# Hybrid layer: stick-breaking attention, spatial gating unit, squared-ReLU feed-forward

A Trainium2 kernel in Tile, and a series of changes to it. Each change is traced through the code, then its result is given.

Every matmul except the one into `rp` has its fp32 operands split into a float32r high part and a float32r remainder, and `mm3` accumulates three products in PSUM. `by_token` and `by_column` stream weight chunks through `wpool`, accumulate into four `ps_acc` banks and hand each to an evacuation function. Between chunks `step()` runs one queued piece of other work from `behind`, such as attention heads, layer norm or group mixing; attention and mixing use `ps_aux` banks. Most SBUF data lies in 80 slots of 2 KiB per partition under the single tag `slot`. Tile orders the engines through tracked reads and writes, and a slot is reused after the last access to its tile.

## The reference

~~~python
import jax, jax.numpy as jnp
from jax import lax
import numpy as np
D_MODEL = 2048
BATCH = 1
SEQ = 512
DEPTH = 1
CHUNK = 64
Q_BLOCK = 128
SB_HEADS = 8
SB_HEAD_DIM = 128
SB_WIDTH = SB_HEADS * SB_HEAD_DIM
SGU_GROUPS = 8
SGU_GROUP_DIM = 128
SGU_WIDTH = SGU_GROUPS * SGU_GROUP_DIM
SGU_LEN = 128
D_FF = 4 * D_MODEL
IN_COLS = 3 * SB_WIDTH + 2 * SGU_WIDTH + 2 * D_MODEL
EPS = 1e-6
kernel_name = "hybrid_stickbreak_sgu_block"
def rms_norm(x, g):
    xf = x.astype(jnp.float32)
    y = xf * lax.rsqrt(jnp.mean(xf * xf, axis=-1, keepdims=True) + EPS)
    return (y * g.astype(jnp.float32)).astype(x.dtype)
def layer_norm(x, g, b):
    xf = x.astype(jnp.float32)
    mu = jnp.mean(xf, axis=-1, keepdims=True)
    xc = xf - mu
    y = xc * lax.rsqrt(jnp.mean(xc * xc, axis=-1, keepdims=True) + EPS)
    return (y * g.astype(jnp.float32) + b.astype(jnp.float32)).astype(x.dtype)
def stick_breaking_attention(q, k, v):
    seq = q.shape[2]
    scale = SB_HEAD_DIM ** -0.5
    outs = []
    for blk in range(seq // Q_BLOCK):
        q0 = blk * Q_BLOCK
        kend = q0 + Q_BLOCK
        qb = q[:, :, q0:kend].astype(jnp.float32)
        kb = k[:, :, :kend].astype(jnp.float32)
        vb = v[:, :, :kend]
        z = jnp.einsum('bhtd,bhsd->bhts', qb, kb) * scale
        t_idx = q0 + jnp.arange(Q_BLOCK)[:, None]
        s_idx = jnp.arange(kend)[None, :]
        past = s_idx < t_idx
        log_keep = jnp.where(past, jax.nn.log_sigmoid(-z), 0.0)
        tail = lax.cumsum(log_keep, axis=3, reverse=True) - log_keep
        log_a = jax.nn.log_sigmoid(z) + tail
        a = jnp.where(past, jnp.exp(log_a), 0.0)
        outs.append(jnp.einsum('bhts,bhsd->bhtd', a.astype(v.dtype), vb))
    return jnp.concatenate(outs, axis=2)
def spatial_gating(u, v, ln_g, ln_b, w_s, b_s):
    bsz, seq, _ = v.shape
    v = layer_norm(v, ln_g, ln_b)
    vc = v.reshape(bsz, seq // SGU_LEN, SGU_LEN, SGU_GROUPS, SGU_GROUP_DIM)
    pos = jnp.arange(SGU_LEN)
    mask = (pos[None, :] // CHUNK) <= (pos[:, None] // CHUNK)
    w = jnp.where(mask[None], w_s, jnp.zeros_like(w_s))
    mixed = jnp.einsum('gij,bcjgd->bcigd', w, vc) + b_s.T[:, :, None]
    return u * mixed.reshape(bsz, seq, SGU_WIDTH)
def setup_inputs(seed: int = 0) -> dict:
    key = jax.random.key(seed)
    ks = jax.random.split(key, 16)
    f32 = jnp.float32
    nrm = lambda k, shape, s: jax.random.normal(k, shape, f32) * s
    return {
        "x": nrm(ks[0], (BATCH, SEQ, D_MODEL), 1.0),
        "g_mix": 1.0 + nrm(ks[1], (DEPTH, D_MODEL), 0.05),
        "w_in": nrm(ks[2], (DEPTH, D_MODEL, IN_COLS), D_MODEL ** -0.5),
        "g_q": 1.0 + nrm(ks[3], (DEPTH, SB_HEADS, SB_HEAD_DIM), 0.05),
        "g_k": 1.0 + nrm(ks[4], (DEPTH, SB_HEADS, SB_HEAD_DIM), 0.05),
        "sgu_ln_g": 1.0 + nrm(ks[5], (DEPTH, SGU_WIDTH), 0.05),
        "sgu_ln_b": nrm(ks[6], (DEPTH, SGU_WIDTH), 0.02),
        "w_spatial": nrm(ks[7], (DEPTH, SGU_GROUPS, SGU_LEN, SGU_LEN), SGU_LEN ** -0.5),
        "b_spatial": 1.0 + nrm(ks[8], (DEPTH, SGU_GROUPS, SGU_LEN), 0.05),
        "w_oa": nrm(ks[9], (DEPTH, SB_WIDTH, D_MODEL), SB_WIDTH ** -0.5),
        "w_ob": nrm(ks[10], (DEPTH, SGU_WIDTH, D_MODEL), SGU_WIDTH ** -0.5),
        "w_out": nrm(ks[11], (DEPTH, D_MODEL, D_MODEL), D_MODEL ** -0.5),
        "g_ff": 1.0 + nrm(ks[12], (DEPTH, D_MODEL), 0.05),
        "w_ff1": nrm(ks[13], (DEPTH, D_MODEL, D_FF), D_MODEL ** -0.5),
        "w_ff2": nrm(ks[14], (DEPTH, D_FF, D_MODEL), D_FF ** -0.5),
    }
def reference(x, g_mix, w_in, g_q, g_k, sgu_ln_g, sgu_ln_b, w_spatial, b_spatial,
              w_oa, w_ob, w_out, g_ff, w_ff1, w_ff2):
    bsz, seq, _ = x.shape
    splits = [SB_WIDTH, 2 * SB_WIDTH, 3 * SB_WIDTH,
              3 * SB_WIDTH + SGU_WIDTH, 3 * SB_WIDTH + 2 * SGU_WIDTH,
              3 * SB_WIDTH + 2 * SGU_WIDTH + D_MODEL]
    for l in range(DEPTH):
        h = rms_norm(x, g_mix[l])
        proj = h @ w_in[l]
        q, k, v_sb, u, v_sg, gate_a, gate_b = jnp.split(proj, splits, axis=-1)
        q = rms_norm(q.reshape(bsz, seq, SB_HEADS, SB_HEAD_DIM), g_q[l])
        k = rms_norm(k.reshape(bsz, seq, SB_HEADS, SB_HEAD_DIM), g_k[l])
        v_sb = v_sb.reshape(bsz, seq, SB_HEADS, SB_HEAD_DIM)
        o = stick_breaking_attention(q.transpose(0, 2, 1, 3), k.transpose(0, 2, 1, 3),
                                     v_sb.transpose(0, 2, 1, 3))
        y_a = o.transpose(0, 2, 1, 3).reshape(bsz, seq, SB_WIDTH) @ w_oa[l]
        u = jax.nn.gelu(u, approximate=False)
        v_sg = jax.nn.gelu(v_sg, approximate=False)
        s = spatial_gating(u, v_sg, sgu_ln_g[l], sgu_ln_b[l], w_spatial[l], b_spatial[l])
        y_b = s @ w_ob[l]
        merged = jax.nn.sigmoid(gate_a) * y_a + jax.nn.sigmoid(gate_b) * y_b
        x = x + merged @ w_out[l]
        h2 = rms_norm(x, g_ff[l])
        x = x + jnp.square(jax.nn.relu(h2 @ w_ff1[l])) @ w_ff2[l]
    return x
_drawn_inputs = setup_inputs
def setup_inputs(seed=0):
    import zlib
    import numpy as np
    out = dict(_drawn_inputs(seed))
    spreads = {}
    factors = {'g_q': 7.947, 'g_k': 7.617, 'sgu_ln_g': 3.799, 'sgu_ln_b': 8.0, 'b_spatial': 3.626}
    for name, (base, spread) in spreads.items():
        noise = np.random.default_rng([zlib.crc32(name.encode()), seed]).standard_normal(out[name].shape)
        drawn = base * np.exp(spread * noise) if base else spread * noise
        out[name] = __import__('jax').numpy.asarray(drawn.astype(out[name].dtype))
    for name, factor in factors.items():
        out[name] = (out[name] * factor).astype(out[name].dtype)
    return out
~~~

## The kernel

This version passes the check below.

~~~python
import collections
from contextlib import ExitStack
import concourse.bass as bass
import concourse.tile as tile
from concourse import mybir
from concourse.masks import make_identity
from concourse._compat import with_exitstack
F32 = mybir.dt.float32
F32R = mybir.dt.float32r
AF = mybir.ActivationFunctionType
ALU = mybir.AluOpType
AX = mybir.AxisListType
P = 128
D = 2048
S = 512
NTB = S // P
KT = D // P
HEADS = 8
SBW = 1024
SGW = 1024
GROUPS = 8
DFF = 4 * D
EPS = 1e-6
CK = 2
W = 512
@with_exitstack
def tile_hybrid_layer(ctx: ExitStack, tc: tile.TileContext, x, g_mix, w_in, g_q, g_k, ln_g, ln_b,
                      w_sp, b_sp, w_oa, w_ob, w_out, g_ff, w_ff1, w_ff2, out):
    nc = tc.nc
    const = ctx.enter_context(tc.tile_pool(name="const", bufs=1))
    wpool = ctx.enter_context(tc.tile_pool(name="wpool", bufs=3))
    small = ctx.enter_context(tc.tile_pool(name="small", bufs=8))
    slots = ctx.enter_context(tc.tile_pool(name="slots", bufs=80))
    ps_acc = ctx.enter_context(tc.tile_pool(name="ps_acc", bufs=5, space=bass.MemoryType.PSUM))
    ps_aux = ctx.enter_context(tc.tile_pool(name="ps_aux", bufs=3, space=bass.MemoryType.PSUM))
    def slot(name, dt=F32):
        return slots.tile([P, 512], dt, name=name, tag="slot")
    def acc(name):
        return ps_acc.tile([P, 512], F32, name=name, tag="acc")
    def aux(name):
        return ps_aux.tile([P, 512], F32, name=name, tag="aux")
    def tiny(n, name):
        return small.tile([P, n], F32, name=name, tag=f"tiny{n}")
    def f32(ap):
        return ap.bitcast(F32)
    def mm3(o, lh, rh, start, stop):
        nc.tensor.matmul(o, lhsT=lh[0], rhs=rh[0], start=start, stop=False)
        nc.tensor.matmul(o, lhsT=lh[0], rhs=rh[1], start=False, stop=False)
        nc.tensor.matmul(o, lhsT=lh[1], rhs=rh[0], start=False, stop=stop)
    state = {"load": None}
    behind = collections.deque()
    def step():
        if behind:
            behind.popleft()()
    def flush():
        while behind:
            step()
    def weight(wap, kt, c0):
        raw = wpool.tile([P, CK, W], F32, name="w_raw", tag="w_raw", bufs=3)
        state["load"] = nc.sync.dma_start(
            out=raw, in_=wap[kt * P:(kt + CK) * P, c0:c0 + W].rearrange("(k p) c -> p k c", p=P))
        hi = wpool.tile([P, CK, W], F32R, name="w_hi", tag="w_hi", bufs=3)
        nc.scalar.copy(out=hi, in_=raw)
        lo = wpool.tile([P, CK, W], F32R, name="w_lo", tag="w_lo", bufs=3)
        nc.vector.tensor_tensor(out=lo, in0=raw, in1=f32(hi), op=ALU.subtract)
        return hi, lo
    def split(src, name, scale=None):
        hi, lo = slot(name + "_hi", F32R), slot(name + "_lo", F32R)
        split_to(hi, lo, src, scale)
        return hi, lo
    def split_to(hi, lo, src, scale=None):
        if scale is None:
            nc.scalar.copy(out=hi, in_=src)
            nc.vector.tensor_tensor(out=lo, in0=src, in1=f32(hi), op=ALU.subtract)
        else:
            nc.scalar.activation(out=hi, in_=src, func=AF.Copy, scale=scale)
            nc.vector.scalar_tensor_tensor(out=lo, in0=src, scalar=scale, in1=f32(hi),
                                           op0=ALU.mult, op1=ALU.subtract)
    def by_token(wap, c0, lhs, nk, evac, name):
        o = [acc(name) for _ in range(NTB)]
        for kt in range(0, nk, CK):
            hi, lo = weight(wap, kt, c0)
            for tb in range(NTB):
                for k in range(CK):
                    a = [part[:, tb * P:(tb + 1) * P] for part in lhs(kt + k)]
                    mm3(o[tb], a, (hi[:, k, :], lo[:, k, :]), kt + k == 0, kt + k == nk - 1)
            step()
        for tb in range(NTB):
            evac(tb, o[tb])
    def by_column(wap, c0, rhs, nk, evac, name):
        o = [acc(name) for _ in range(W // P)]
        for kt in range(0, nk, CK):
            hi, lo = weight(wap, kt, c0)
            for c in range(W // P):
                for k in range(CK):
                    a = [part[:, k, c * P:(c + 1) * P] for part in (hi, lo)]
                    mm3(o[c], a, rhs(kt + k), kt + k == 0, kt + k == nk - 1)
            step()
        for c in range(W // P):
            evac(c, o[c])
    ident = const.tile([P, P], F32, name="ident")
    make_identity(nc, ident)
    ones = const.tile([P, P], F32, name="ones")
    nc.gpsimd.memset(ones, 1.0)
    past = const.tile([P, P], F32, name="past")
    nc.gpsimd.memset(past, 1.0)
    nc.gpsimd.affine_select(out=past, in_=past, compare_op=ALU.is_gt, fill=0.0, base=0,
                            pattern=[[-1, P]], channel_multiplier=1)
    later = const.tile([P, P], F32, name="later")
    nc.gpsimd.memset(later, 0.0)
    nc.gpsimd.affine_select(out=later, in_=later, compare_op=ALU.is_gt,
                            fill=1.0, base=0, pattern=[[-1, P]], channel_multiplier=1)
    mhalf = const.tile([P, 4], F32, name="mhalf")
    nc.gpsimd.memset(mhalf, -0.5)
    def rsqrt(ms, n, name):
        r = tiny(n, name)
        nc.gpsimd.tensor_tensor(out=r, in0=ms, in1=mhalf[:, :n], op=ALU.pow)
        return r
    xq = {}
    def load_x(q):
        for tb in range(NTB):
            t = slot("xq")
            nc.sync.dma_start(out=t, in_=x[tb * P:(tb + 1) * P, q * 512:(q + 1) * 512])
            xq[tb, q] = t
    load_x(0)
    gains = const.tile([48, P], F32, name="gains")
    nc.sync.dma_start(out=gains[0:16, :], in_=g_mix.rearrange("o (k p) -> (o k) p", p=P))
    nc.sync.dma_start(out=gains[16:32, :], in_=g_ff.rearrange("o (k p) -> (o k) p", p=P))
    nc.sync.dma_start(out=gains[32:40, :], in_=g_q[0])
    nc.sync.dma_start(out=gains[40:48, :], in_=g_k[0])
    gp = aux("gp")
    nc.tensor.transpose(out=gp[:, :48], in_=gains, identity=ident[:48, :48])
    gT = const.tile([P, 48], F32, name="gT")
    nc.vector.tensor_copy(out=gT, in_=gp[:, :48])
    hT = []
    def load_h(q):
        for kt in range(4 * q, 4 * q + 4):
            t = aux("xT")
            for tb in range(NTB):
                c = (kt % 4) * P
                nc.tensor.transpose(out=t[:, tb * P:(tb + 1) * P], in_=xq[tb, q][:, c:c + P],
                                    identity=ident)
            hT.append(split(t, "hT", gT[:, kt:kt + 1]))
    def hT_of(k):
        if k == len(hT):
            load_h(k // 4)
        return hT[k]
    ss = const.tile([P, NTB, 4], F32, name="ss")
    rstd = const.tile([P, NTB], F32, name="rstd")
    rstd_b = const.tile([P, S], F32, name="rstd_b")
    def scale_of_x():
        for q in range(4):
            for tb in range(NTB):
                sq = slot("sq")
                nc.scalar.activation(out=sq, in_=xq[tb, q], func=AF.Square,
                                     accum_out=ss[:, tb, q:q + 1])
        ms = tiny(4, "ms")
        nc.vector.tensor_reduce(out=ms, in_=ss, axis=AX.X, op=ALU.add)
        nc.vector.tensor_scalar(out=ms, in0=ms, scalar1=1.0 / D, scalar2=EPS, op0=ALU.mult, op1=ALU.add)
        nc.gpsimd.tensor_tensor(out=rstd, in0=ms, in1=mhalf, op=ALU.pow)
        rp = aux("rp")
        for tb in range(NTB):
            dg = slot("dg")
            nc.vector.tensor_scalar(out=dg[:, :P], in0=ident, scalar1=rstd[:, tb:tb + 1], scalar2=None,
                                    op0=ALU.mult)
            nc.tensor.matmul(rp[:, tb * P:(tb + 1) * P], lhsT=ones, rhs=dg[:, :P], start=True, stop=True)
        nc.vector.tensor_copy(out=rstd_b, in_=rp)
    behind.extend([lambda: load_x(1), lambda: None, lambda: load_x(2), lambda: None,
                   lambda: load_x(3), lambda: None, scale_of_x])
    win = w_in[0]
    oT = [None] * HEADS
    scale = float(P) ** -0.5
    def heads_of(c0, g0, half, name):
        n, parts = [], []
        def evac(tb, o):
            raw = slot(name + "_raw")
            nc.scalar.activation(out=raw, in_=o, func=AF.Copy, scale=rstd[:, tb:tb + 1])
            sq = slot("sq")
            nc.gpsimd.tensor_tensor(out=sq, in0=raw, in1=raw, op=ALU.mult)
            m = tiny(4, "m")
            nc.vector.tensor_reduce(out=m, in_=sq.rearrange("p (h d) -> p h d", d=P), axis=AX.X,
                                    op=ALU.add)
            nc.vector.tensor_scalar(out=m, in0=m, scalar1=1.0 / P, scalar2=EPS, op0=ALU.mult,
                                    op1=ALU.add)
            r = rsqrt(m, 4, "r")
            raw3 = raw.rearrange("p (h d) -> p h d", d=P)
            nc.vector.tensor_tensor(out=raw3, in0=raw3, in1=r.unsqueeze(2).to_broadcast([P, 4, P]),
                                    op=ALU.mult)
            n.append(raw)
        by_token(win, c0 + half * W, hT_of, KT, evac, name)
        def head(h):
            t = aux(name + "T")
            for tb in range(NTB):
                nc.tensor.transpose(out=t[:, tb * P:(tb + 1) * P], in_=n[tb][:, h * P:(h + 1) * P],
                                    identity=ident)
            g = g0 + half * 4 + h
            parts.append(split(t, name + "T", gT[:, g:g + 1]))
        behind.extend([lambda h=h: head(h) for h in range(4)])
        return parts
    def attention(half, qT, kT, v):
        a, aT = {}, {}
        def weights(h):
            room = {0: ("a", 384), 1: ("b", 0), 2: ("a", 0), 3: ("c", 0)}
            beta = {k: slot("beta") for k in "abc"}
            for tb in (3, 2, 1, 0):
                n = (tb + 1) * P
                key, c = room[tb]
                z = aux("z")
                mm3(z[:, :n], [q[:, tb * P:n] for q in qT[h]], [k[:, :n] for k in kT[h]], True, True)
                b = beta[key][:, c:c + n]
                keep = slot("keep")
                nc.scalar.activation(out=keep[:, :n], in_=z[:, :n], func=AF.Sigmoid, scale=-scale)
                nc.scalar.activation(out=b, in_=z[:, :n], func=AF.Sigmoid, scale=scale)
                nc.vector.tensor_tensor(out=keep[:, n - P:n], in0=keep[:, n - P:n], in1=later, op=ALU.max)
                rest = small.tile([P, S + 1], F32, name="rest", tag="rest", bufs=2)
                nc.gpsimd.memset(rest[:, n:n + 1], 1.0)
                nc.vector.tensor_tensor_scan(out=rest[:, :n][:, ::-1], data0=keep[:, :n][:, ::-1],
                                             data1=keep[:, :n][:, ::-1], initial=1.0,
                                             op0=ALU.mult, op1=ALU.min)
                nc.gpsimd.tensor_tensor(out=b[:, n - P:], in0=b[:, n - P:], in1=past, op=ALU.mult)
                nc.vector.tensor_tensor(out=b, in0=b, in1=rest[:, 1:n + 1], op=ALU.mult)
                a[h, tb] = b
        def turn(h):
            hi = {k: slot("aT_hi", F32R) for k in "abc"}
            lo = {k: slot("aT_lo", F32R) for k in "abc"}
            for sb in range(NTB):
                t = aux("aT")
                for tb in range(sb, NTB):
                    nc.tensor.transpose(out=t[:, tb * P:(tb + 1) * P],
                                        in_=a[h, tb][:, sb * P:(sb + 1) * P], identity=ident)
                key, c = {0: ("a", 0), 1: ("b", 0), 2: ("c", 0), 3: ("b", 384)}[sb]
                n = S - sb * P
                parts = hi[key][:, c:c + n], lo[key][:, c:c + n]
                split_to(*parts, t[:, sb * P:])
                aT[h, sb] = parts
        def product(h):
            o = aux("o")
            for sb in range(NTB):
                mm3(o[:, sb * P:], [p[:, h * P:(h + 1) * P] for p in v[sb]], aT[h, sb],
                    sb == 0, sb == NTB - 1)
            oT[half * 4 + h] = split(o, "oT")
        steps = []
        for h in range(4):
            steps.append([lambda h=h: weights(h)])
            steps.append(([lambda h=h: product(h - 1)] if h else []) + [lambda h=h: turn(h)])
        steps.append([lambda: product(3)])
        return [lambda fs=fs: [f() for f in fs] for fs in steps]
    for half in range(2):
        qT = heads_of(0, 32, half, "q")
        kT = heads_of(SBW, 40, half, "k")
        v = []
        by_token(win, 2 * SBW + half * W, hT_of, KT,
                 lambda tb, o, v=v: v.append(split(o, "v", rstd[:, tb:tb + 1])), "v")
        behind.extend(attention(half, qT, kT, v))
    def gate(c0, name):
        g = []
        def evac(c, o):
            s = slot(name)
            nc.vector.tensor_tensor(out=s, in0=o, in1=rstd_b, op=ALU.mult)
            nc.scalar.activation(out=s, in_=s, func=AF.Sigmoid)
            g.append(s)
        by_column(win, c0, hT_of, KT, evac, name)
        return g
    GA = 3 * SBW + 2 * SGW
    merged_a = []
    ga = [gate(GA, "ga"), gate(GA + W, "ga")]
    flush()
    for j in range(D // W):
        g = ga[j] if j < 2 else gate(GA + j * W, "ga")
        def evac_a(c, o):
            m = slot("merged_a")
            nc.vector.tensor_tensor(out=m, in0=o, in1=g[c], op=ALU.mult)
            merged_a.append(m)
        by_column(w_oa[0], j * W, lambda k: oT[k], SBW // P, evac_a, "ya")
    vg = {}
    VS = 3 * SBW + SGW
    for half in range(2):
        def evac_v(tb, o):
            t = slot("vg")
            nc.scalar.activation(out=t, in_=o, func=AF.Gelu, scale=rstd[:, tb:tb + 1])
            vg[tb, half] = t
        by_token(win, VS + half * W, hT_of, KT, evac_v, "vg")
    ref = state["load"]
    lng, lnb = [], []
    with tc.issue_after(ref.ins):
        for half in range(2):
            for src, dst, nm in ((ln_g, lng, "lng"), (ln_b, lnb, "lnb")):
                t = slot(nm)
                nc.sync.dma_start(out=t, in_=src[:, half * W:(half + 1) * W].to_broadcast([P, W]))
                dst.append(t)
    vn = {}
    def normed(tb):
        st = tiny(12, "st")
        for half in range(2):
            nc.vector.bn_stats(out=st[:, half * 6:half * 6 + 6], in_=vg[tb, half])
        mv = tiny(2, "mv")
        nc.vector.bn_aggr(out=mv, in_=st)
        ve = tiny(1, "ve")
        nc.vector.tensor_scalar(out=ve, in0=mv[:, 1:2], scalar1=EPS, scalar2=None, op0=ALU.add)
        r = rsqrt(ve, 1, "r")
        for half in range(2):
            t = vg[tb, half]
            y = slot("y")
            nc.vector.tensor_scalar(out=y, in0=t, scalar1=mv[:, 0:1], scalar2=r, op0=ALU.subtract,
                                    op1=ALU.mult)
            nc.gpsimd.tensor_tensor(out=y, in0=y, in1=lng[half], op=ALU.mult)
            nc.gpsimd.tensor_tensor(out=y, in0=y, in1=lnb[half], op=ALU.add)
            vn[tb, half] = split(y, "vn")
    behind.extend([lambda tb=tb: normed(tb) for tb in range(NTB)])
    u = []
    for half in range(2):
        def evac_u(c, o):
            t = slot("u")
            nc.vector.tensor_tensor(out=t, in0=o, in1=rstd_b, op=ALU.mult)
            nc.scalar.activation(out=t, in_=t, func=AF.Gelu)
            u.append(t)
        by_column(win, 3 * SBW + half * W, hT_of, KT, evac_u, "u")
    wsT = []
    with tc.issue_after(ref.ins):
        ws, bs = [], []
        for half in range(2):
            t = slot("ws")
            nc.sync.dma_start(out=t.rearrange("p (g j) -> p g j", g=4),
                              in_=w_sp[0, half * 4:half * 4 + 4].rearrange("g i j -> i g j"))
            ws.append(t)
            t = slot("bs")
            nc.sync.dma_start(out=t, in_=b_sp.rearrange("o g i -> o (g i)")[:, half * W:(half + 1) * W]
                              .to_broadcast([P, W]))
            bs.append(t)
    def spatial(half):
        t = aux("wsT")
        for g in range(4):
            nc.tensor.transpose(out=t[:, g * P:(g + 1) * P], in_=ws[half][:, g * P:(g + 1) * P],
                                identity=ident)
        m = slot("wsm")
        nc.vector.tensor_copy(out=m[:64, :], in_=t[:64, :])
        m3 = m.rearrange("p (g i) -> p g i", g=4)
        nc.vector.memset(m3[64:, :, :64], 0.0)
        nc.vector.tensor_copy(out=m3[64:, :, 64:],
                              in_=t.rearrange("p (g i) -> p g i", g=4)[64:, :, 64:])
        wsT.append(split(m, "wsT"))
    sT = []
    def mixed(g):
        half, c = g // 4, (g % 4) * P
        o = aux("mix")
        for tb in range(NTB):
            mm3(o[:, tb * P:(tb + 1) * P], [p[:, c:c + P] for p in vn[tb, half]],
                [p[:, c:c + P] for p in wsT[half]], True, True)
        t = slot("smix")
        nc.vector.tensor_tensor(out=t.rearrange("p (b i) -> p b i", b=NTB),
                                in0=o.rearrange("p (b i) -> p b i", b=NTB),
                                in1=bs[half][:, c:c + P].unsqueeze(1).to_broadcast([P, NTB, P]),
                                op=ALU.add)
        nc.gpsimd.tensor_tensor(out=t, in0=t, in1=u[g], op=ALU.mult)
        sT.append(split(t, "sT"))
    flush()
    spatial(0)
    spatial(1)
    behind.extend([lambda g=g: mixed(g) for g in range(GROUPS)])
    mT = []
    for j in range(D // W):
        g = gate(GA + D + j * W, "gb")
        flush()
        def evac_b(c, o):
            m = slot("merged")
            nc.vector.tensor_tensor(out=m, in0=o, in1=g[c], op=ALU.mult)
            nc.gpsimd.tensor_tensor(out=m, in0=m, in1=merged_a[j * 4 + c], op=ALU.add)
            mT.append(split(m, "mT"))
        by_column(w_ob[0], j * W, lambda k: sT[k], SGW // P, evac_b, "yb")
    x2 = {}
    h2T = []
    ss2 = const.tile([P, NTB, 4], F32, name="ss2")
    for j in range(D // W):
        def evac_x(tb, o):
            t = x2[tb, j]
            nc.vector.tensor_tensor(out=t, in0=o, in1=t, op=ALU.add)
            sq = slot("sq")
            nc.scalar.activation(out=sq, in_=t, func=AF.Square, accum_out=ss2[:, tb, j:j + 1])
        ref = state["load"]
        with tc.issue_after(ref.ins):
            for tb in range(NTB):
                t = slot("x2")
                nc.sync.dma_start(out=t, in_=x[tb * P:(tb + 1) * P, j * W:(j + 1) * W])
                x2[tb, j] = t
        by_token(w_out[0], j * W, lambda k: mT[k], KT, evac_x, "xo")
        def turned(c, j=j):
            t = aux("x2T")
            for tb in range(NTB):
                nc.tensor.transpose(out=t[:, tb * P:(tb + 1) * P], in_=x2[tb, j][:, c * P:(c + 1) * P],
                                    identity=ident)
            k = 16 + j * 4 + c
            h2T.append(split(t, "h2T", gT[:, k:k + 1]))
        behind.extend([lambda c=c, turned=turned: turned(c) for c in range(4)])
    ms2 = tiny(4, "ms2")
    nc.vector.tensor_reduce(out=ms2, in_=ss2, axis=AX.X, op=ALU.add)
    nc.vector.tensor_scalar(out=ms2, in0=ms2, scalar1=1.0 / D, scalar2=EPS, op0=ALU.mult, op1=ALU.add)
    rr = const.tile([P, NTB], F32, name="rr")
    nc.vector.reciprocal(out=rr, in_=ms2)
    NF = 2
    for f in range(DFF // (NF * W)):
        act = []
        def evac_f(c, o):
            t = slot("relu")
            nc.scalar.activation(out=t, in_=o, func=AF.Relu)
            nc.vector.tensor_tensor(out=t, in0=t, in1=t, op=ALU.mult)
            act.append(split(t, "act"))
        for i in range(NF):
            by_column(w_ff1[0], (f * NF + i) * W, lambda k: h2T[k], KT, evac_f, "f1")
        for j in range(D // W):
            def evac_y(tb, o):
                t = x2[tb, j]
                nc.vector.scalar_tensor_tensor(out=t, in0=o, scalar=rr[:, tb:tb + 1], in1=t,
                                               op0=ALU.mult, op1=ALU.add)
                if f == DFF // (NF * W) - 1:
                    nc.sync.dma_start(out=out[tb * P:(tb + 1) * P, j * W:(j + 1) * W], in_=t)
            by_token(w_ff2[0][f * NF * W:(f + 1) * NF * W, :], j * W, lambda k: act[k], NF * W // P,
                     evac_y, "f2")
_INS = ["x", "g_mix", "w_in", "g_q", "g_k", "sgu_ln_g", "sgu_ln_b", "w_spatial", "b_spatial",
        "w_oa", "w_ob", "w_out", "g_ff", "w_ff1", "w_ff2"]
def kernel(**inputs):
    import numpy as np
    import concourse.bacc as bacc
    from concourse.bass_utils import run_bass_kernel_spmd as run
    nc = bacc.Bacc("TRN2", target_bir_lowering=False, num_devices=1)
    arrays, args = {}, {}
    for name in _INS:
        a = np.ascontiguousarray(inputs[name])
        arrays[f"in_{name}_dram"] = a
        args[name] = nc.dram_tensor(f"in_{name}_dram", a.shape, mybir.dt.from_np(a.dtype),
                                    kind="ExternalInput").ap()
    out = nc.dram_tensor("out_0_dram", (S, D), F32, kind="ExternalOutput").ap()
    args["x"] = args["x"][0]
    with tile.TileContext(nc, schedule_with_timeline_sim=True) as tc:
        tile_hybrid_layer(tc, *[args[n] for n in _INS], out)
    r = run(nc, [arrays], core_ids=[0])
    return r.results[0]["out_0_dram"].reshape(1, S, D)
~~~

## The check

Each version is built for the chip and then run in the instruction-level simulator with its race detector on. The run must end, and the outputs must be finite and agree with the reference within bounds. A version can fail by a data race (a PSUM bank conflict among them), a semaphore race, a deadlock, NaN or inf, wrong values, a read of memory that it has not written, or a refusal by the build. The simulator fills memory that was never written with NaN and refuses most reads of bytes that still belong to an earlier tile. Tile gives a tile its slot at its first write; tiles of one tag take their slots in the order in which the code first writes them, while other ready work may be reordered; a deadlock over slots is found when the kernel is built.

## Change 1, to the kernel above

~~~diff
--- before.py
+++ after.py
@@ -56,12 +56,12 @@
         while behind:
             step()
     def weight(wap, kt, c0):
-        raw = wpool.tile([P, CK, W], F32, name="w_raw", tag="w_raw", bufs=3)
+        raw = wpool.tile([P, CK, W], F32, name="w_raw", tag="w_raw")
         state["load"] = nc.sync.dma_start(
             out=raw, in_=wap[kt * P:(kt + CK) * P, c0:c0 + W].rearrange("(k p) c -> p k c", p=P))
-        hi = wpool.tile([P, CK, W], F32R, name="w_hi", tag="w_hi", bufs=3)
+        hi = wpool.tile([P, CK, W], F32R, name="w_hi", tag="w_hi")
         nc.scalar.copy(out=hi, in_=raw)
-        lo = wpool.tile([P, CK, W], F32R, name="w_lo", tag="w_lo", bufs=3)
+        lo = wpool.tile([P, CK, W], F32R, name="w_lo", tag="w_lo")
         nc.vector.tensor_tensor(out=lo, in0=raw, in1=f32(hi), op=ALU.subtract)
         return hi, lo
     def split(src, name, scale=None):
@@ -211,7 +211,6 @@
                 keep = slot("keep")
                 nc.scalar.activation(out=keep[:, :n], in_=z[:, :n], func=AF.Sigmoid, scale=-scale)
                 nc.scalar.activation(out=b, in_=z[:, :n], func=AF.Sigmoid, scale=scale)
-                nc.vector.tensor_tensor(out=keep[:, n - P:n], in0=keep[:, n - P:n], in1=later, op=ALU.max)
                 rest = small.tile([P, S + 1], F32, name="rest", tag="rest", bufs=2)
                 nc.gpsimd.memset(rest[:, n:n + 1], 1.0)
                 nc.vector.tensor_tensor_scan(out=rest[:, :n][:, ::-1], data0=keep[:, :n][:, ::-1],
~~~

The change lets `w_raw`, `w_hi` and `w_lo` take their slot count from `wpool` and deletes the `ALU.max` of `keep` with `later` ahead of the scan in `weights`. Two things are to be checked: whether each weight tag still has the slots that `weight` relies on, and whether `rest` at each past position still holds only factors from positions earlier than the query.

`wpool` is opened with `bufs=3`, and a tile call without a count takes its pool's. `w_raw`, `w_hi` and `w_lo` are three tags, so each has three slots. One `weight` call first-writes one tile of each. The weight path is intact.

In `weights`, row p of block `tb` is query tb·128 + p, and its non-past columns are those from p on in the last 128. `keep[:, :n]` now reaches the scan as Sigmoid(-scale·z) in all n columns. The scan runs downward from column n - 1. Its state never exceeds 1, so `op1=ALU.min` against the same `keep` returns the plain product, and `rest[s]` is the product of `keep` from s to n - 1.

Multiplying by `past` zeroes only `b`. A past weight at s takes `rest[s + 1]`, which holds 128 - p factors at or after the query: 128 for p = 0, one for p = 127. The reference has `log_keep` 0 there, a factor of 1. With `g_q` and `g_k` scaled near 8 many factors lie close to 0, so the attention weights are finite but wrong.

Verdict: it gives wrong values.

Result: the version gave wrong values.

~~~text
output 0 (1, 512, 2048): relative error 2.700e-01 (under 2e-2 is asked for); farthest at (0, 148, 1050): 1.3445086479187012 for -1.7029039859771729
~~~

## Change 2, to the kernel above

~~~diff
--- before.py
+++ after.py
@@ -383,14 +383,13 @@
                 nc.sync.dma_start(out=t, in_=x[tb * P:(tb + 1) * P, j * W:(j + 1) * W])
                 x2[tb, j] = t
         by_token(w_out[0], j * W, lambda k: mT[k], KT, evac_x, "xo")
-        def turned(c, j=j):
+        for c in range(4):
             t = aux("x2T")
             for tb in range(NTB):
                 nc.tensor.transpose(out=t[:, tb * P:(tb + 1) * P], in_=x2[tb, j][:, c * P:(c + 1) * P],
                                     identity=ident)
             k = 16 + j * 4 + c
             h2T.append(split(t, "h2T", gT[:, k:k + 1]))
-        behind.extend([lambda c=c, turned=turned: turned(c) for c in range(4)])
     ms2 = tiny(4, "ms2")
     nc.vector.tensor_reduce(out=ms2, in_=ss2, axis=AX.X, op=ALU.add)
     nc.vector.tensor_scalar(out=ms2, in0=ms2, scalar1=1.0 / D, scalar2=EPS, op0=ALU.mult, op1=ALU.add)
@@ -430,7 +429,7 @@
                                     kind="ExternalInput").ap()
     out = nc.dram_tensor("out_0_dram", (S, D), F32, kind="ExternalOutput").ap()
     args["x"] = args["x"][0]
-    with tile.TileContext(nc, schedule_with_timeline_sim=True) as tc:
+    with tile.TileContext(nc) as tc:
         tile_hybrid_layer(tc, *[args[n] for n in _INS], out)
     r = run(nc, [arrays], core_ids=[0])
     return r.results[0]["out_0_dram"].reshape(1, S, D)
~~~

The change issues the transposes and splits that fill `h2T` directly after each `by_token` of `w_out` instead of queueing them in `behind`, and drops `schedule_with_timeline_sim=True`. Two things are to be checked: whether each `x2T` transpose reads `x2[tb, j]` only after `evac_x` has added into it, and whether `slots` and `ps_aux` can serve first writes in code order without deadlock under the default scheduling.

`by_token` calls `evac_x` for all four `tb` before it returns, and `evac_x` adds `o` into `x2[tb, j]`. The inline transposes follow in code and read those tiles, so each is a tracked read after write and waits for the add. `h2T` is appended in order j·4 + c with gain column 16 + j·4 + c, the order in which `h2T[k]` is read.

At j = 3 the tag `slot` holds 32 `mT`, 16 `x2`, 24 `h2T` and one `sq`: 73 of 80. In code order one `x2T` is live at a time in three `ps_aux` banks. In this stretch the earliest unfinished instruction therefore finds its slot under any scheduling.

Code order first asks for an 81st slot at `sT_lo` of `mixed(1)`: 32 `hT`, 16 `merged_a`, 16 `vn`, 4 `wsT`, 2 `bs`, 6 `u`, 2 `sT`, `smix` and `sT_hi` fill 80. The matmuls of `mixed(2)` and `mixed(3)` are ready and need only two `ps_aux` banks. Finishing them frees 8 `vn` and 2 `wsT`, and `sT_lo` proceeds.

Verdict: it passes the check.

Result: the version passed the check.

## Change 3, to the kernel above

This one passes the check and is taken as given; some later changes start from it.

~~~diff
--- before.py
+++ after.py
@@ -56,12 +56,12 @@
         while behind:
             step()
     def weight(wap, kt, c0):
-        raw = wpool.tile([P, CK, W], F32, name="w_raw", tag="w_raw", bufs=3)
+        raw = wpool.tile([P, CK, W], F32, name="w_raw", tag="w_raw")
         state["load"] = nc.sync.dma_start(
             out=raw, in_=wap[kt * P:(kt + CK) * P, c0:c0 + W].rearrange("(k p) c -> p k c", p=P))
-        hi = wpool.tile([P, CK, W], F32R, name="w_hi", tag="w_hi", bufs=3)
+        hi = wpool.tile([P, CK, W], F32R, name="w_hi", tag="w_hi")
         nc.scalar.copy(out=hi, in_=raw)
-        lo = wpool.tile([P, CK, W], F32R, name="w_lo", tag="w_lo", bufs=3)
+        lo = wpool.tile([P, CK, W], F32R, name="w_lo", tag="w_lo")
         nc.vector.tensor_tensor(out=lo, in0=raw, in1=f32(hi), op=ALU.subtract)
         return hi, lo
     def split(src, name, scale=None):
~~~

## Change 4, to the kernel above

~~~diff
--- before.py
+++ after.py
@@ -289,7 +289,7 @@
                 nc.sync.dma_start(out=t, in_=src[:, half * W:(half + 1) * W].to_broadcast([P, W]))
                 dst.append(t)
     vn = {}
-    def normed(tb):
+    for tb in range(NTB):
         st = tiny(12, "st")
         for half in range(2):
             nc.vector.bn_stats(out=st[:, half * 6:half * 6 + 6], in_=vg[tb, half])
@@ -306,7 +306,6 @@
             nc.gpsimd.tensor_tensor(out=y, in0=y, in1=lng[half], op=ALU.mult)
             nc.gpsimd.tensor_tensor(out=y, in0=y, in1=lnb[half], op=ALU.add)
             vn[tb, half] = split(y, "vn")
-    behind.extend([lambda tb=tb: normed(tb) for tb in range(NTB)])
     u = []
     for half in range(2):
         def evac_u(c, o):
~~~

The change runs the layer-norm body of `normed` inline for all token blocks before the `u` projection, instead of queueing it in `behind` to run between that projection's weight steps. Two things are to be checked: whether `slots` can hold the `y` and `vn` tiles beside everything live at that point, and whether the now function-level `tb`, `half`, `t` and `r` leave every later closure reading its intended value.

Before the loop the tag `slot` holds 32 `hT`, 16 `merged_a`, 8 `vg`, 2 `lng` and 2 `lnb`: 60 of 80. One pass over (tb, half) first-writes `y`, reads `vg[tb, half]` for the last time, writes `vn_hi` and `vn_lo`, and lets `y` go: a net gain of one. The highest count falls at `vn_lo` of tb = 2, half = 1: 65 + 1 - 1 + 2 = 67. At tb = 3 the `lng` and `lnb` tiles are read last, which leaves 32 + 16 + 16 = 64. Eight `u`, two `ws` and two `bs` then make 76. The slots suffice.

Of the closures around the loop, `evac_v` reads the outer `half`, but `by_token` has called it inside its own iteration. `evac_u`, `evac_x` and `turned` bind their own `t`. `spatial` takes `half` as a parameter, `mixed` sets `half, c` itself, and `rsqrt` has a local `r`. `behind` was emptied by `flush()` ahead of the `w_oa` loop, so `step()` during `u` has nothing to run. Every `vn[tb, half]` is filled before `mixed` reads it.

Verdict: it passes the check.

Result: the version passed the check.

## Change 5, on top of change 3

~~~diff
--- before.py
+++ after.py
@@ -30,9 +30,9 @@
     const = ctx.enter_context(tc.tile_pool(name="const", bufs=1))
     wpool = ctx.enter_context(tc.tile_pool(name="wpool", bufs=3))
     small = ctx.enter_context(tc.tile_pool(name="small", bufs=8))
-    slots = ctx.enter_context(tc.tile_pool(name="slots", bufs=80))
-    ps_acc = ctx.enter_context(tc.tile_pool(name="ps_acc", bufs=5, space=bass.MemoryType.PSUM))
-    ps_aux = ctx.enter_context(tc.tile_pool(name="ps_aux", bufs=3, space=bass.MemoryType.PSUM))
+    slots = ctx.enter_context(tc.tile_pool(name="slots", bufs=76))
+    ps_acc = ctx.enter_context(tc.tile_pool(name="ps_acc", bufs=6, space=bass.MemoryType.PSUM))
+    ps_aux = ctx.enter_context(tc.tile_pool(name="ps_aux", bufs=2, space=bass.MemoryType.PSUM))
     def slot(name, dt=F32):
         return slots.tile([P, 512], dt, name=name, tag="slot")
     def acc(name):
@@ -106,9 +106,9 @@
     nc.gpsimd.memset(past, 1.0)
     nc.gpsimd.affine_select(out=past, in_=past, compare_op=ALU.is_gt, fill=0.0, base=0,
                             pattern=[[-1, P]], channel_multiplier=1)
-    later = const.tile([P, P], F32, name="later")
+    later = const.tile([P, S], F32, name="later")
     nc.gpsimd.memset(later, 0.0)
-    nc.gpsimd.affine_select(out=later, in_=later, compare_op=ALU.is_gt,
+    nc.gpsimd.affine_select(out=later[:, S - P:], in_=later[:, S - P:], compare_op=ALU.is_gt,
                             fill=1.0, base=0, pattern=[[-1, P]], channel_multiplier=1)
     mhalf = const.tile([P, 4], F32, name="mhalf")
     nc.gpsimd.memset(mhalf, -0.5)
@@ -211,12 +211,11 @@
                 keep = slot("keep")
                 nc.scalar.activation(out=keep[:, :n], in_=z[:, :n], func=AF.Sigmoid, scale=-scale)
                 nc.scalar.activation(out=b, in_=z[:, :n], func=AF.Sigmoid, scale=scale)
-                nc.vector.tensor_tensor(out=keep[:, n - P:n], in0=keep[:, n - P:n], in1=later, op=ALU.max)
                 rest = small.tile([P, S + 1], F32, name="rest", tag="rest", bufs=2)
                 nc.gpsimd.memset(rest[:, n:n + 1], 1.0)
                 nc.vector.tensor_tensor_scan(out=rest[:, :n][:, ::-1], data0=keep[:, :n][:, ::-1],
-                                             data1=keep[:, :n][:, ::-1], initial=1.0,
-                                             op0=ALU.mult, op1=ALU.min)
+                                             data1=later[:, S - n:][:, ::-1], initial=1.0,
+                                             op0=ALU.mult, op1=ALU.max)
                 nc.gpsimd.tensor_tensor(out=b[:, n - P:], in0=b[:, n - P:], in1=past, op=ALU.mult)
                 nc.vector.tensor_tensor(out=b, in0=b, in1=rest[:, 1:n + 1], op=ALU.mult)
                 a[h, tb] = b
~~~

The change resizes `slots` to 76, `ps_acc` to 6 and `ps_aux` to 2, widens `later` to `S` columns, and folds the mask into the scan through `op1=ALU.max`. Two things are to be checked: whether the smaller `slots` and `ps_aux` still serve every first write in code order without deadlock, and whether `later[:, S - n:]` makes `rest` equal the masked running product for every `n`.

Before `spatial(0)` the tag `slot` holds 32 `hT`, 16 `merged_a`, 8 `u`, 16 `vn`, 2 `bs` and 2 `ws`: all 76. The transposes of `spatial(0)` free `ws[0]`, and `wsm` takes that slot. The transposes of `spatial(1)`, running ahead into an `aux` bank, free `ws[1]`, and `wsT_hi` takes it. `wsT_lo` needs a 77th.

`wsm` and `wsT_hi` are held for the subtraction that writes `wsT_lo`. `vn`, `u` and `bs` wait for `mixed`, whose `mm3` stops at its second matmul on `rh[1]`, which is `wsT_lo`. `merged_a` waits for `evac_b`, hence for `sT` out of `mixed`. `hT` is read by four `gb` gates; after the first, the next `acc` tiles belong to `w_ob` and need `sT`. Both `ps_aux` banks are occupied, one by `wsT` of `spatial(1)`, the other by the half-done `mix`. The circle is closed.

The mask is sound: `later[:, S - n:]` ends in the triangle for every n, so `ALU.max` gives 1 at non-past columns. The build stops before that matters.

Verdict: it deadlocks.

Result: the version deadlocked.

~~~text
DeadlockException: Deadlock detected!
Tile wsT_lo_5590 (needed by I-5592, InstTensorTensor from kernel.py::74) is waiting for a slot of tag 'slot' of pool 'slots' (bufs=76); all of that tag's slots are held by bs_5574, bs_5578, hT_hi_125, hT_hi_134, hT_hi_143, hT_hi_152, hT_hi_229, hT_hi_238, hT_hi_247, hT_hi_256, hT_hi_333, hT_hi_342, hT_hi_351, hT_hi_360, hT_hi_437, hT_hi_446, hT_hi_455, hT_hi_464, hT_lo_126, hT_lo_135, hT_lo_144, hT_lo_153, hT_lo_230, hT_lo_239, hT_lo_248, hT_lo_257, hT_lo_334, hT_lo_343, hT_lo_352, hT_lo_361, hT_lo_438, hT_lo_447, hT_lo_456, hT_lo_465, merged_a_3532, merged_a_3534, merged_a_3536, merged_a_3538 [cut]
Tile mix_5690 (needed by I-5691, InstMatmult from kernel.py::47) is waiting for a slot of tag 'aux' of pool 'ps_aux' (bufs=2); all of that tag's slots are held by mix_5640, wsT_5593.
[cut]
~~~

## Change 6, on top of change 3

~~~diff
--- before.py
+++ after.py
@@ -106,9 +106,9 @@
     nc.gpsimd.memset(past, 1.0)
     nc.gpsimd.affine_select(out=past, in_=past, compare_op=ALU.is_gt, fill=0.0, base=0,
                             pattern=[[-1, P]], channel_multiplier=1)
-    later = const.tile([P, P], F32, name="later")
+    later = const.tile([P, S], F32, name="later")
     nc.gpsimd.memset(later, 0.0)
-    nc.gpsimd.affine_select(out=later, in_=later, compare_op=ALU.is_gt,
+    nc.gpsimd.affine_select(out=later[:, S - P:], in_=later[:, S - P:], compare_op=ALU.is_gt,
                             fill=1.0, base=0, pattern=[[-1, P]], channel_multiplier=1)
     mhalf = const.tile([P, 4], F32, name="mhalf")
     nc.gpsimd.memset(mhalf, -0.5)
@@ -211,12 +211,11 @@
                 keep = slot("keep")
                 nc.scalar.activation(out=keep[:, :n], in_=z[:, :n], func=AF.Sigmoid, scale=-scale)
                 nc.scalar.activation(out=b, in_=z[:, :n], func=AF.Sigmoid, scale=scale)
-                nc.vector.tensor_tensor(out=keep[:, n - P:n], in0=keep[:, n - P:n], in1=later, op=ALU.max)
                 rest = small.tile([P, S + 1], F32, name="rest", tag="rest", bufs=2)
                 nc.gpsimd.memset(rest[:, n:n + 1], 1.0)
                 nc.vector.tensor_tensor_scan(out=rest[:, :n][:, ::-1], data0=keep[:, :n][:, ::-1],
-                                             data1=keep[:, :n][:, ::-1], initial=1.0,
-                                             op0=ALU.mult, op1=ALU.min)
+                                             data1=later[:, S - n:][:, ::-1], initial=1.0,
+                                             op0=ALU.mult, op1=ALU.max)
                 nc.gpsimd.tensor_tensor(out=b[:, n - P:], in0=b[:, n - P:], in1=past, op=ALU.mult)
                 nc.vector.tensor_tensor(out=b, in0=b, in1=rest[:, 1:n + 1], op=ALU.mult)
                 a[h, tb] = b
~~~

The change widens `later` to `S` columns with its triangle in the last `P`, and replaces the separate masking of `keep` with a scan whose `op1` is `ALU.max` against `later`. Two things are to be checked: whether the reversed scan gives 1 at non-past positions and the product of `keep` elsewhere, and whether all SBUF pools fit in a partition with the wider `later`.

`later` is 0 in columns 0 to 383. In the last 128 `affine_select` keeps 0 where p - j > 0 and fills 1.0 elsewhere. `later[:, S - n:]` has n columns for n = 128, 256, 384 and 512 and always ends in that triangle. Read backwards, each scan step gives max(`keep`·state, `later`). From column n - 1 down to the query's own column `later` is 1 and the product at most 1, so the state is exactly 1. At past columns `later` is 0 and the product is not negative, so the state is the product of `keep` over past positions. `rest[:, 1:n + 1]` therefore carries the exponential of the reference's `tail`.

Per partition, with tiles padded to 32 bytes, `slots` takes 80·2048 = 163,840 bytes and `wpool` 9·4096 = 36,864. `small` takes 8·(32 + 32 + 32 + 64) + 2·2080 = 5,440. `const` takes 6,560, of which `later` is 2,048. The total is 212,704. The Trainium skill, "SBUF — State Buffer", puts the usable space near 208 KiB, which is 212,992. The pools fit.

Verdict: it passes the check.

Result: the version passed the check.

## Change 7, to the kernel above

~~~diff
--- before.py
+++ after.py
@@ -239,15 +239,11 @@
                 mm3(o[:, sb * P:], [p[:, h * P:(h + 1) * P] for p in v[sb]], aT[h, sb],
                     sb == 0, sb == NTB - 1)
             oT[half * 4 + h] = split(o, "oT")
-        steps = []
-        for h in range(4):
-            steps.append([lambda h=h: weights(h)])
-            steps.append(([lambda h=h: product(h - 1)] if h else []) + [lambda h=h: turn(h)])
-        steps.append([lambda: product(3)])
-        return [lambda fs=fs: [f() for f in fs] for fs in steps]
+        steps = [[(weights, 0)], [], [(weights, 1)], [(turn, 0)], [(weights, 2)], [(product, 0), (turn, 1)], [(weights, 3)], [(product, 1), (turn, 2)], [], [(product, 2), (turn, 3)], [], [(product, 3)]]
+        return [lambda fs=fs: [f(h) for f, h in fs] for fs in steps]
     for half in range(2):
-        qT = heads_of(0, 32, half, "q")
-        kT = heads_of(SBW, 40, half, "k")
+        qT = heads_of(0, 16, half, "q")
+        kT = heads_of(SBW, 24, half, "k")
         v = []
         by_token(win, 2 * SBW + half * W, hT_of, KT,
                  lambda tb, o, v=v: v.append(split(o, "v", rstd[:, tb:tb + 1])), "v")
~~~

The change replaces the generated attention steps with an explicit twelve-entry list that includes empty steps, and passes 16 and 24 as `g0` to `heads_of` for `q` and `k`. Two things are to be checked: whether each head's `weights`, `turn` and `product` run in dependency order with enough `slots` for the tiles kept live, and whether `gT[:, g]` selects the `g_q` and `g_k` columns.

The list places `weights`, `turn` and `product` of each head in that order: head 0 at entries 0, 3 and 5, head 3 at 6, 9 and 11. Half 0's twelve entries use the eight steps of the next `q` projection and four of `k`, which leaves four for the new `q` heads. Half 1's run inside the sixteen steps of two `ga` gates. Within attention the slot count is highest at `weights(2)` of half 1: 32 `hT`, 8 `oT`, 8 `v`, 8 `qT` and `kT`, 3 old `beta`, 6 `aT`, 3 new `beta` and one `keep`, 69 of 80. Order and space hold.

`gains` rows 0 to 15 hold `g_mix`, 16 to 31 `g_ff`, 32 to 39 `g_q` and 40 to 47 `g_k`, and `gT` is its transpose. `head` uses column `g0 + half * 4 + h`. With 16 and 24 that is 16 to 23 for `q` and 24 to 31 for `k`, all of them `g_ff`. Those columns are written, so nothing unwritten is read. `g_ff` lies near 1, while `g_q` and `g_k` carry factors 7.947 and 7.617. The scores shrink about sixtyfold, the sigmoids flatten, and attention comes out wrong.

Verdict: it gives wrong values.

Result: the version gave wrong values.

~~~text
output 0 (1, 512, 2048): relative error 1.672e-01 (under 2e-2 is asked for); farthest at (0, 449, 1281): -2.399564266204834 for 0.15023839473724365
~~~
